# A change to a kernel

A Trainium2 kernel in Tile for eight cores. Each change is traced through the code before it is run; then its result is given, and at the end why.

## The inputs

From the reference program:

~~~python
D_MODEL = 2048
BATCH = 1
SEQ = 256
DEPTH = 2
N_META = 16
EPS = 1e-6
NEG = -1e30
ATT_BLOCK = 128
SWA_HEADS = 16
SWA_KV_HEADS = 4
SWA_HEAD_DIM = 64
SWA_WINDOW = 128
MLA_HEADS = 16
MLA_Q_RANK = 512
MLA_KV_RANK = 256
MLA_NOPE_DIM = 64
MLA_ROPE_DIM = 32
MLA_V_DIM = 64
ROPE_THETA = 10000.0
REC_EXPAND = 128
REC_HEADS = D_MODEL // REC_EXPAND
REC_VDIM = D_MODEL // REC_HEADS
REC_CHUNK = 64
D_FF = 5632
CONV_WIDTH = 3
N_ATT_LAYERS = (DEPTH + 1) // 2
N_REC_LAYERS = DEPTH // 2
SWA_Q = SWA_HEADS * SWA_HEAD_DIM
SWA_KV = SWA_KV_HEADS * SWA_HEAD_DIM
ATT_IN = SWA_Q + 2 * SWA_KV + MLA_Q_RANK + MLA_KV_RANK + MLA_ROPE_DIM
ATT_OUT = SWA_Q + MLA_HEADS * MLA_V_DIM
REC_K = REC_HEADS * REC_EXPAND
REC_V = REC_HEADS * REC_VDIM
REC_IN = 2 * REC_K + 2 * REC_V
kernel_name = 'hybrid_swa_mla_hgrn2_convffn_meta'
_drawn_inputs = setup_float32
def setup_float32(seed: int = 0) -> dict:
    key = jax.random.key(0)
    ks = jax.random.split(key, 24)
    f32 = jnp.float32
    def w(k, shape, fan_in):
        return jax.random.normal(k, shape, f32) * (fan_in ** -0.5)
    def gain(k, shape):
        return 1.0 + 0.02 * jax.random.normal(k, shape, f32)
    NA, NR = N_ATT_LAYERS, N_REC_LAYERS
    return {
        'x': jax.random.normal(ks[0], (BATCH, SEQ, D_MODEL), f32),
        'meta_tokens': jax.random.normal(ks[1], (N_META, D_MODEL), f32),
        'mix_norm': gain(ks[2], (DEPTH, D_MODEL)),
        'ffn_norm': gain(ks[3], (DEPTH, D_MODEL)),
        'final_norm': gain(ks[4], (D_MODEL,)),
        'att_w_in': w(ks[5], (NA, D_MODEL, ATT_IN), D_MODEL),
        'att_sinks': 0.5 * jax.random.normal(ks[6], (NA, SWA_HEADS), f32),
        'mla_q_norm': gain(ks[7], (NA, MLA_Q_RANK)),
        'mla_w_uq': w(ks[8], (NA, MLA_Q_RANK, MLA_HEADS * (MLA_NOPE_DIM + MLA_ROPE_DIM)), MLA_Q_RANK),
        'mla_kv_norm': gain(ks[9], (NA, MLA_KV_RANK)),
        'mla_w_ukv': w(ks[10], (NA, MLA_KV_RANK, MLA_HEADS * (MLA_NOPE_DIM + MLA_V_DIM)), MLA_KV_RANK),
        'att_w_out': w(ks[11], (NA, ATT_OUT, D_MODEL), ATT_OUT),
        'rec_w_in': w(ks[12], (NR, D_MODEL, REC_IN), D_MODEL),
        'rec_lower_bounds': jax.random.normal(ks[13], (NR, REC_K), f32),
        'rec_out_norm': gain(ks[14], (NR, REC_VDIM)),
        'rec_w_out': w(ks[15], (NR, REC_V, D_MODEL), REC_V),
        'ffn_w_up': w(ks[16], (DEPTH, D_MODEL, D_FF), D_MODEL),
        'ffn_w_gate': w(ks[17], (DEPTH, D_MODEL, D_FF), D_MODEL),
        'ffn_conv_w': w(ks[18], (DEPTH, CONV_WIDTH, D_FF), CONV_WIDTH),
        'ffn_conv_b': 0.01 * jax.random.normal(ks[19], (DEPTH, D_FF), f32),
        'ffn_w_down': w(ks[20], (DEPTH, D_FF, D_MODEL), D_FF),
    }
def setup_float32(seed=0):
    import zlib
    import numpy as np
    out = dict(_drawn_inputs(seed))
    spreads = {}
    factors = {'mix_norm': 3.524,
     'final_norm': 8.204,
     'att_sinks': 64.0,
     'mla_q_norm': 8.0,
     'mla_kv_norm': 8.0,
     'rec_out_norm': 18.172,
     'ffn_conv_b': 39.971,
     'ffn_norm': 8.0}
    for name, (base, spread) in spreads.items():
        noise = np.random.default_rng([zlib.crc32(name.encode()), seed]).standard_normal(out[name].shape)
        drawn = base * np.exp(spread * noise) if base else spread * noise
        out[name] = jnp.asarray(drawn.astype(out[name].dtype))
    for name, factor in factors.items():
        out[name] = (out[name] * factor).astype(out[name].dtype)
    return out
def setup_inputs():
    return {k: jnp.asarray(v).astype(jnp.bfloat16) for k, v in setup_float32(0).items()}
~~~

## The kernel

This version passes the check below. Parts that the changes do not touch are left out, as marked.

~~~python
import numpy as np
import ml_dtypes
import concourse.bass as bass
from concourse import mybir
A = mybir.AluOpType
F = mybir.ActivationFunctionType
X = mybir.AxisListType.X
BF, F16, F32, I32 = mybir.dt.bfloat16, mybir.dt.float16, mybir.dt.float32, mybir.dt.int32
CORES = ("core_a", "core_b", "hbm")
EPS = 1e-6
D = 2048
# ... lines 12 to 19 stand in the diff
        "x": (None, None, CORES),
        "meta_tokens": (None, CORES),
        "mix_norm": (None, CORES),
        "ffn_norm": (None, CORES),
        "final_norm": (CORES,),
        "att_w_in": (None, CORES, None),
# ... lines 26 to 38 left out
def _consts16():
# ... lines 40 to 49 left out
    swa = np.where((d >= 0) & (d < 128), 0.0, -60000.0)
    mla = np.where(d >= 0, 0.0, -60000.0)
    for nm, m in (("swa", swa), ("mla", mla)):
# ... lines 53 to 64 left out
def _consts32():
# ... lines 66 to 68 left out
    sn = np.concatenate([-sin, sin], 0)
# ... lines 70 to 77 left out
def _pack(parts, dt):
    off, cols, o = {}, [], 0
    for n, a in parts.items():
        off[n] = (o, a.shape[1])
        cols.append(a)
        o += a.shape[1]
    return np.ascontiguousarray(np.concatenate(cols, 1).astype(dt)), off
def kernel(tc, ins, outs):
    nc = tc.nc
    V, S, P, T = nc.vector, nc.scalar, nc.gpsimd, nc.tensor
    out = outs[0]
    G = [list(range(8))]
# ... lines 90 to 99 stand in the diff
    pe = early.__enter__()
    pz = tc.sbuf_pool(name="s1p", bufs=1)
    pz_ = pz
    pz = pz.__enter__()
    def mm():
        return pm.tile([128, 512], F32, name="mm", tag="mm")
# ... lines 106 to 121 stand in the diff
    b16, ob = _pack(pk16b, np.float16)
    rot, selm = _consts32()
    dA, dB = nc.inline_tensor(a16, name="c16a"), nc.inline_tensor(b16, name="c16b")
    dR, dS = nc.inline_tensor(rot, name="crot"), nc.inline_tensor(selm, name="csel")
    dbf = nc.inline_tensor(np.eye(128).astype(ml_dtypes.bfloat16), name="cbf")
    xA = pz.tile([72, 2, 256], BF, name="xA")
    xB = pz.tile([128, 256], BF, name="xB")
    identb = pp.tile([128, 128], BF, name="identb")
    graw = pz.tile([5, 256], BF, name="graw")
    w1 = [pz.tile([128, 2336], BF, name=f"w1{c}") for c in range(2)]
    t16a = pp.tile([128, a16.shape[1]], F16, name="t16a")
    t16b = pp.tile([128, b16.shape[1]], F16, name="t16b")
    rott = pe.tile([128, 544], F32, name="rott")
    sel = pe.tile([16, 256], F32, name="sel")
    lraw = pe.tile([128, 1], BF, name="lraw")
    sraw = pe.tile([128, 2], BF, name="sraw")
    wuq_raw = pe.tile([128, 4, 192], BF, name="wuq_raw")
# ... lines 139 to 145 stand in the diff
    nc.scalar.dma_start(out=identb[:], in_=dbf[:, :])
# ... lines 147 to 155 stand in the diff
        ld(out=lraw[16 * a:16 * a + 16, :], in_=ins[src][0].rearrange("(q a) -> a q", a=w)[a % 4].rearrange("(q o) -> q o", o=1))
    ld(out=rott[64:128, :], in_=dR[:, :])
    ld(out=sel[:], in_=dS[:, :])
    ld(out=sraw[:], in_=ins["att_sinks"][0:1, :].broadcast_to([128, 2]))
    ld(out=t16b[:], in_=dB[:, :])
    ld(out=wuq_raw[:], in_=ins["mla_w_uq"][0].rearrange("(p a) n -> p a n", a=4))
    ld(out=wukv[:], in_=ins["mla_w_ukv"][0].rearrange("(p a) n -> p a n", a=2))
    ld(out=cwraw[0:6, :], in_=ins["ffn_conv_w"].rearrange("l i p -> (l i) p"))
    ld(out=cwraw[6:8, :], in_=ins["ffn_conv_b"][:, :])
    ld(out=oraw[:], in_=ins["rec_out_norm"].rearrange("a p -> p a"))
# ... lines 166 to 171 stand in the diff
    P.memset(onesb[:], 1.0)
    P.memset(ones16[:], 1.0)
    P.memset(ones32[:], 1.0)
    for k, v in enumerate((EPS, EPS / (YS * YS), CLAMP)):
        P.memset(cst[:, k:k + 1], v)
    eps1, epsy, clamp = (cst[:, k:k + 1] for k in range(3))
    gains = pp.tile([128, 2, 5], F32, name="gains")
    gsc = pp.tile([128, 2, 5], F32, name="gsc")
# ... lines 180 to 190 left out
    wuq = pe.tile([128, 4, 2, 128], BF, name="wuq")
    wukk = pe.tile([128, 2, 128], BF, name="wukk")
# ... lines 193 to 204 left out
        ps = tp(BF)
# ... lines 206 to 210 left out
    N = [h[1] for h in HALVES]
# ... lines 212 to 218 left out
    og = [[sh(pp, [128, 8, N[i]], F16, f"og{i}_{k}") for k in range(2)] for i in range(2)]
    actg = [[sh(pp, [128, 8 if j < 5 else 4, N[i]], F16, f"act{i}_{j}") for j in range(6)] for i in range(2)]
    zd = [[sh(pe, [128, 8, N[i]], F16, f"zd{i}_{k}") for k in range(3)] for i in range(2)]
    latg = [sh(pe, [128, 6, N[i]], F16, f"latg{i}") for i in range(2)]
# ... lines 223 to 225 left out
    with tc.collective(replica_groups=G, shared_outs=[t[:] for t in shared], sems=NSEM) as cc:
        nsem = [0]
        def send(dst, src, acq, **how):
            sem = cc.sems[nsem[0]]
            nsem[0] += 1
            inc = cc.remote_dma_broadcast_einops(dst, src, remote_sem=sem, **how)
# ... lines 232 to 235 left out
        def rows_to_rstd(i, g8, scale, eps, name, lo=0):
# ... lines 237 to 242 left out
        def sigmoid(dst, x, t):
            S.activation(t, x, F.Relu, bias=clamp[0:dst.shape[0], :])
            S.activation(t, t, F.Exp, bias=clamp[0:dst.shape[0], :], scale=-1.0)
            S.activation(t, t, F.Ln, bias=1.0)
            S.activation(dst, t, F.Exp, scale=-1.0)
        def send_ss(pool, i, sq, k, lo=0):
            n = N[i] - lo
            ps = tp()
            for c in range(2):
                T.matmul(ps[0:1, 0:n], onesb[:, 0:1], sq[:, c, :], start=c == 0, stop=c == 1)
# ... lines 253 to 259 stand in the diff
            for c in range(2):
                for k, (q0, qn) in enumerate(tiles):
                    src = xA[:, k, 128 * c:128 * c + 128] if i == 0 else xB[:, 128 * c:128 * c + 128]
                    T.transpose(pv[:, c, q0 - t0:q0 - t0 + qn], src, identb[0:qn, 0:qn])
            h1 = pz.tile([128, 2, n], F16, name=f"h1{i}")
            for c in range(2):
                V.tensor_scalar(h1[:, c, :], pv[:, c, :], gains[:, c, 0:1], None, A.mult)
# ... lines 267 to 273 stand in the diff
            zr = pz.tile([128, n], F16, name=f"zr{i}")
            def group(lts, evict):
                ps = mm()
                for k, lt in enumerate(lts):
                    for c in range(2):
                        T.matmul(ps[:, k * n:k * n + n], lt(c), h1[:, c, :], start=c == 0, stop=c == 1)
                evict(ps[:, 0:len(lts) * n].rearrange("p (k t) -> p k t", t=n))
            def lat(a):
                o, w = (1536, 4) if a < 4 else (2048, 2)
                return lambda c: w1[c][:, o + a % 4:o + 128 * w:w]
            if i == 0:
                for c in range(2):
                    V.tensor_copy(wkv[c][:].rearrange("p (j s d) -> p j s d", j=4, s=2),
# ... lines 287 to 292 stand in the diff
            V.tensor_copy(zr[96:128, :], ps[96:128, 0:n])
            send(zd[i][2][0:96], zl[:], zd[i][2][:], rearrange="R (S q) a t -> S (a q) R t", sizes={"q": 16})
            for j0 in range(0, 4, 2):
                def ev(p, j0=j0):
                    for s2 in range(2):
                        dst = zkv[:].rearrange("p (j s) t -> p j s t", s=2)[:, j0:j0 + 2, s2, :]
# ... lines 299 to 309 stand in the diff
            for c in range(2):
                h = hs[i][:, c, lo:]
                if scale == 1.0:
# ... lines 313 to 316 left out
            sq = pp.tile([128, 2, n], BF, name="sq", tag=f"sq{i}")
            S.activation(sq[:], hs[i][:, :, lo:], F.Square)
            return y, sq
# ... lines 320 to 329 stand in the diff
            for c in range(2):
# ... lines 331 to 353 stand in the diff
        abuf = [pp.tile([128, 274], F16, name=f"abuf{j}") for j in range(6)]
        for j in range(6):
            P.memset(abuf[j][:, 0:2], 0.0)
        def ffn_up(l, i, ssk):
            lo = 14 if l == 1 and i == 0 else 0
            t0, nl = HALVES[i][0] + lo, N[i] - lo
            la = 2 if lo else 0
            n = nl - la
            r16 = rows_to_rstd(i, ssg[i][ssk], 1.0 / (D * YS * YS), epsy, f"r16_{l}{i}", lo)
            hv = hview(i, lo)
# ... lines 364 to 371 stand in the diff
                        T.matmul(dst, wf(k), hv[:, k // 2, k % 2, la:], start=k == 0, stop=k == 15)
                if j < 5:
                    def col(s_):
                        if j < 2:
                            return lambda k: wa[l][k // 8][:, k % 8, s_, 128 * j:128 * j + 128]
                        o = 512 * s_ + 128 * (j - 2)
                        return lambda k: wb[l][k // 4][:, k % 4, o:o + 128]
                    gate, up = ps[:, 0:nl], ps[:, 256:256 + n]
                    run(gate, col(1))
                    run(up, col(0), la)
                else:
                    run(ps[:, 0:nl], lambda k: wb[l][k // 4][:, k % 4, 384:512])
                    gate, up = ps[64:128, 0:nl], ps[0:64, la:nl]
                rg = r16[0:m, :] if j < 5 else r16[64:128, :]
                a = abuf[j]
# ... lines 387 to 393 stand in the diff
                V.scalar_tensor_tensor(c1[0:m, :], a[0:m, 1 + b0:1 + b0 + n], tap(1), c1[0:m, :], A.mult, A.add)
                V.scalar_tensor_tensor(c1[0:m, :], a[0:m, b0:b0 + n], tap(0), c1[0:m, :], A.mult, A.add)
                V.tensor_tensor(w[0:m, :], w[0:m, :], c1[0:m, :], A.mult)
                sg = pp.tile([128, n], F32, name="sg", tag="sg", bufs=3)
                sigmoid(sg[0:m, :], c1[0:m, :], c1[0:m, :])
                ac = pp.tile([128, n], F16, name="ac", tag="ac", bufs=6)
                V.tensor_tensor(ac[0:m, :], w[0:m, :], sg[0:m, :], A.mult)
                dst = actg[i][j][:, :, 0:n]
# ... lines 402 to 405 left out
        def ffn_down(l, i, gi, ssk):
            lo = 16 if l == 1 and i == 0 else 0
            n = N[i] - lo
            pss = [mm(), mm()]
            for c in range(2):
                for j in range(6):
                    nr = 8 if j < 5 else 4
                    for r in range(nr):
                        T.matmul(pss[c][:, 0:n], wdn[l][j][:, r, 128 * c:128 * c + 128], actg[i][j][:, r, 0:n],
# ... lines 415 to 444 stand in the diff
        vs = pt_.tile([128, 3, 64], F16, name="vs")
        vm = pt_.tile([128, 3, 128], F16, name="vm")
        qm = [[pt_.tile([128, N[i]], F16, name=f"qm{i}{h}") for h in range(2)] for i in range(2)]
        km = [pt_.tile([128, 272], F16, name=f"km{h}") for h in range(2)]
        def redsum(dst, src, rows, lhsT):
            for r in range(8):
                T.matmul(dst, lhsT, src[rows, r, :], start=r == 0, stop=r == 7)
# ... lines 452 to 457 stand in the diff
            c32t = pt_.tile([128, n], F32, name=f"c32{i}")
            V.tensor_tensor(c32t[0:96, :], psl[0:96, 0:n], rstd[0:96, :], A.mult)
            lsq = pt_.tile([128, n], F16, name=f"lsq{i}")
            cg = pt_.tile([128, n], F16, name=f"cg{i}")
# ... lines 462 to 480 stand in the diff
                    T.matmul(psr[64:96, s_ * n:s_ * n + n], C16[w][96:128, :], zd[i][2][96:128, r, :],
                             start=r == 0, stop=r == 7, tile_position=(96, 64))
            ra = pt_.tile([128, n], F32, name=f"ra{i}")
            rb = pt_.tile([128, n], F32, name=f"rb{i}")
            V.tensor_tensor(ra[64:96, :], psr[64:96, 0:n], rott[64:96, t0:t0 + n], A.mult)
            V.tensor_tensor(rb[64:96, :], psr[64:96, n:2 * n], rott[64:96, 272 + t0:272 + t0 + n], A.mult)
# ... lines 487 to 533 stand in the diff
                    S.activation(es[0:qn, h:c:2], nm_[0:qn, h:c:2], F.Exp, bias=sink[0:qn, h:h + 1])
# ... lines 535 to 549 stand in the diff
            ptv = pst[:, 0:nkt * 2 * n].rearrange("p (k h q) -> p k h q", k=nkt, h=2)
            for kt in range(nkt):
                k0, kn = KT[kt]
                for h in range(2):
                    for k in range(nq):
                        T.transpose(ptv[0:kn, kt, h, qn * k:qn * k + qn], pw[:, k, h, k0:k0 + kn], id16[0:qn, 0:qn])
# ... lines 556 to 561 stand in the diff
                    T.matmul(pob[64 * h:64 * h + 64, 0:n], vals(h, kt, kn), PT[0:kn, kt, h, :], start=kt == 0, stop=kt == nkt - 1)
# ... lines 563 to 573 stand in the diff
            c = len(tiles)
            ps = tp()
            for s_ in range(2):
                T.matmul(ps[:, s_ * n:s_ * n + n], sel[:, 128 * s_:128 * s_ + 128], lssg[i][:], start=True, stop=True)
            rq = pt_.tile([128, 2, n], F32, name=f"rqk{i}")
            rms(rq[:], ps[:, 0:2 * n].rearrange("p (s t) -> p s t", s=2), 1.0, eps1)
            ps = tp()
            for k, (q0, _) in enumerate(tiles):
# ... lines 582 to 636 stand in the diff
        ffn_load_up(1)
        ffn_down(0, 0, 1, 2)
        ffn_down(0, 1, 1, 2)
        ffn_load_down(1)
        RT = (((0, 16), (16, 128)), ((0, 128),))
        q16 = [pr.tile([128, 2, N[i]], F16, name=f"q16_{i}") for i in range(2)]
        k16 = [pr.tile([128, 2, N[i]], F16, name=f"k16_{i}") for i in range(2)]
        Fd = [pr.tile([128, 2, N[i]], F32, name=f"Fd{i}") for i in range(2)]
# ... lines 645 to 654 left out
        def rec_in(i, ssk):
            n = N[i]
            r16 = rows_to_rstd(i, ssg[i][ssk], 1.0 / (D * YS * YS), epsy, f"rr_{i}")
            rb = r16[:].rearrange("p (o t) -> p o t", o=1).broadcast_to([128, 2, n])
            for s_ in (1, 0, 2, 3):
# ... lines 660 to 664 left out
                pv = ps[:, 0:2 * n].rearrange("p (h t) -> p h t", h=2)
                if s_ == 2:
                    V.tensor_tensor(iT[i][:], pv, rb, A.mult)
                    for h in range(2):
                        pz = tp(F16)
# ... lines 670 to 682 left out
        def rec_core(i):
            n = N[i]
            b0 = 16 if i == 0 else 0
            lv = tp()[:, 0:384].rearrange("p (l h t) -> p l h t", l=6, h=2)
            l0 = tp()[0:16, 0:160].rearrange("p (l h t) -> p l h t", l=5, h=2) if i == 0 else None
            A_ = am[i]
# ... lines 689 to 696 left out
                return pr.tile([128, 2, n], F16, name="X", tag=f"X{i}", bufs=3)
            diag(0, q16[i], k16[i])
            Fi, Gi = Fd[i], Gd[i]
            for li, hh in enumerate((1, 2, 4, 8, 16, 32, 64)):
                lo = 0 if hh <= 8 else b0
# ... lines 702 to 704 left out
                Xt = xtile()
# ... lines 706 to 711 left out
                if hh <= 16:
                    diag(li + 1, Xt, Xt)
                    if i == 0 and hh == 8:
                        t0_ = pr.tile([16, 5, 2, 16], F16, name="t0_")
                        V.tensor_tensor(t0_[:], l0, lev[0:16, 0:5, :, 0:16].broadcast_to([16, 5, 2, 16]), A.mult)
                        a0 = pr.tile([16, 2, 16], F32, name="a0")
                        V.tensor_reduce(a0[:], t0_[:].rearrange("p l h t -> p h t l"), X, A.add)
# ... lines 719 to 731 stand in the diff
            V.tensor_reduce(al[:], tl[:].rearrange("p l h t -> p h t l"), X, A.add)
            for b in range(4):
                c = slice(32 * b, 32 * b + 32)
                (S.copy if b % 2 else V.tensor_copy)(A_[c, :, c], al[c, :, :])
            Xt = xtile()
            cross = []
            if i == 0:
                V.tensor_tensor(Xt[:, :, 16:144], q16[0][:, :, 16:144], Fi[:, :, 16:144], A.mult)
                V.tensor_tensor(Xt[:, :, 0:16], k16[0][:, :, 0:16], Gi[:, :, 0:16], A.mult)
                cross.append((Xt, 0, 16, 16, 0))
                V.tensor_tensor(kA[:, :, 0:16], Xt[:, :, 0:16], Fi[:, :, 143:144].broadcast_to([128, 2, 16]), A.mult)
                V.tensor_tensor(kA[:, :, 16:144], k16[0][:, :, 16:144], Gi[:, :, 16:144], A.mult)
# ... lines 744 to 756 stand in the diff
                if i == 0:
                    T.matmul(po[:, h * n:h * n + 16], vr[0:16, h, 0, :], am0[:, h, :], start=True, stop=True)
                dst = po[:, h * n + b0:h * n + b0 + 128]
                for z, (vi, sn, a) in enumerate(cm):
                    T.matmul(dst, vr[0:sn, h, vi, :], a[0:sn, h, :], start=z == 0, stop=False)
                T.matmul(dst, vr[:, h, 2 * i + (1 if i == 0 else 0), :], A_[:, h, :], start=False, stop=True)
            lo = 14 if i == 0 else 0
            w = n - lo
            pov = po[:, 0:2 * n].rearrange("p (h t) -> p h t", h=2)[:, :, lo:]
            sq = pr.tile([128, 2, w], BF, name="osq", tag=f"osq{i}")
            S.activation(sq[:], pov, F.Square)
            ps = tp()
            T.matmul(ps[:, 0:2 * w], onesb[:], sq[:].rearrange("p h t -> p (h t)"), start=True, stop=True)
            gr = pr.tile([128, 2, w], F32, name="gr", tag=f"gr{i}")
            rms(gr[:], ps[:, 0:2 * w].rearrange("p (h t) -> p h t", h=2), 1.0 / 128, eps1)
            V.scalar_tensor_tensor(gr[:], gr[:], ogain[:], sgg[i][:, :, lo:], A.mult, A.mult)
            oo = pr.tile([128, 2, w], F16, name="oo", tag=f"oo{i}")
            for h in range(2):
                V.tensor_tensor(oo[:, h, :], pov[:, h, :], gr[:, h, :], A.mult)
# ... lines 776 to 785 stand in the diff
        rec_proj(1)
        ffn_up(1, 1, 3)
        def final(i, y):
            lo = N[i] - 128
            ps = tp(F16)
            for c in range(2):
                T.transpose(ps[:, 128 * c:128 * c + 128], y[:, c, :], id16)
# ... lines 793 to 801 left out
            for k in range(2):
                r_ = slice(4 * k, 4 * k + 4)
                if k:
                    S.mul(ob_[:, r_, :], gv[:, r_, :], rc[:])
                else:
                    V.tensor_scalar(ob_[:, r_, :], gv[:, r_, :], rc[:], None, A.mult)
                nc.sync.dma_start(out=out[0, 128 * i:128 * i + 128, 1024 * k:1024 * k + 1024].rearrange("t (r f) -> t r f", r=4),
# ... lines 809 to 815 stand in the diff
~~~

## The check

Each version is built for the chip and then run in the instruction-level simulator with its race detector on. The run must end, and the outputs must be finite and agree with the reference within bounds. A version can fail by a data race, a semaphore race, a deadlock, NaN or inf, wrong values, a read of memory that it has not written, or a refusal by the build. The simulator fills memory that was never written with NaN and refuses most reads of bytes that still belong to an earlier tile. Tile gives a tile its slot at its first write; tiles of one tag take their slots in the order in which the code first writes them, while other ready work may be reordered; a deadlock over slots is found when the kernel is built.

## Change 1, to the kernel above

~~~diff
--- before.py
+++ after.py
@@ -12,8 +12,8 @@
 HALVES = ((0, 144, ((0, 72), (72, 72))), (144, 128, ((144, 128),)))
 KT = ((0, 72), (72, 72), (144, 128))
 YS = 16.0
-DEPTH = 3
 AS = 64.0
+WARM = 44
 CLAMP = 40.0
 def input_shard_spec():
     return {
@@ -90,10 +90,8 @@
     pid = nc.sync.partition_id()
     persist = tc.sbuf_pool(name="persist", bufs=1)
     pp = persist.__enter__()
-    psmm = tc.psum_pool(name="psmm", bufs=4)
+    psmm = tc.psum_pool(name="psmm", bufs=6)
     pm = psmm.__enter__()
-    psatt = tc.psum_pool(name="psatt", bufs=1)
-    pa = psatt.__enter__()
     pstp = tc.psum_pool(name="pstp", bufs=2)
     pt = pstp.__enter__()
     early = tc.sbuf_pool(name="early", bufs=1)
@@ -106,16 +104,24 @@
     def tp(dt=F32):
         return pt.tile([128, 512 if dt == F32 else 1024], dt, name="tp", tag="tp")
     wdmas = []
-    def wload(dst, src):
-        d = nc.sync.dma_start(out=dst, in_=src)
-        if len(wdmas) >= DEPTH:
+    ld = nc.sync.dma_start
+    def wload(dst, src, depth=3, after=None):
+        d = ld(out=dst, in_=src)
+        dep = after if after is not None else wdmas[-depth].ins if len(wdmas) >= depth else None
+        if dep is not None:
             tc.add_manual_dep(
-                d.ins, wdmas[-DEPTH].ins.name,
+                d.ins, dep.name,
                 mybir.DependencyInfo(mybir.DependencyClass.Sync, mybir.DependencyReason.DATA),
                 reason="keep the DMA queues shallow for the exchanges",
             )
         wdmas.append(d)
         return d
+    def queue_after(ins, other):
+        tc.add_manual_dep(
+            ins.ins, other.ins.name,
+            mybir.DependencyInfo(mybir.DependencyClass.NoSync, mybir.DependencyReason.DATA),
+            reason="its data comes late",
+        )
     S.preload_act_table_set("natural_log_exp_and_others")
     pk16a, pk16b = _consts16()
     a16, oa = _pack(pk16a, np.float16)
@@ -139,7 +145,6 @@
     wukv = pe.tile([128, 2, 256], BF, name="wukv")
     cwraw = pe.tile([8, 704], BF, name="cwraw")
     oraw = pp.tile([128, 1], BF, name="oraw")
-    ld = nc.sync.dma_start
     ld(out=xA[0:16, 0, :], in_=ins["meta_tokens"][:, :])
     ld(out=xA[16:72, 0, :], in_=ins["x"][0, 0:56, :])
     ld(out=xA[:, 1, :], in_=ins["x"][0, 56:128, :])
@@ -147,9 +152,9 @@
     nc.scalar.dma_start(out=graw[0:2, :], in_=ins["mix_norm"][:, :])
     nc.scalar.dma_start(out=graw[2:4, :], in_=ins["ffn_norm"][:, :])
     nc.scalar.dma_start(out=graw[4:5, :], in_=ins["final_norm"].rearrange("(o p) -> o p", o=1))
+    ld(out=xB[:], in_=ins["x"][0, 128:256, :])
     for c in range(2):
-        wload(w1[c][:], ins["att_w_in"][0, 128 * c:128 * c + 128, :])
-    ld(out=xB[:], in_=ins["x"][0, 128:256, :])
+        ld(out=w1[c][:], in_=ins["att_w_in"][0, 128 * c:128 * c + 128, :])
     ld(out=t16a[:], in_=dA[:, :])
     for a in range(6):
         src, w = ("mla_q_norm", 4) if a < 4 else ("mla_kv_norm", 2)
@@ -166,6 +171,11 @@
     C16 = {n: t16a[:, o:o + w] for n, (o, w) in oa.items()} | {n: t16b[:, o:o + w] for n, (o, w) in ob.items()}
     id16 = C16["ident"]
     onesb = pp.tile([128, 128], BF, name="onesb")
+    warm = pz.tile([128, 128], BF, name="warm")
+    P.memset(warm[:], 0.0)
+    wps = mm()
+    for _ in range(WARM):
+        T.matmul(wps[:, 0:128], warm[:], warm[:], start=True, stop=True)
     ones16 = pp.tile([128, 64], F16, name="ones16")
     ones32 = pp.tile([8, 128], F32, name="ones32")
     cst = pp.tile([128, 3], F32, name="cst")
@@ -253,7 +263,8 @@
             row = pool.tile([1, n], F32, name="ssrow", tag=f"ssrow{i}", bufs=2)
             V.tensor_copy(row[:], ps[0:1, 0:n])
             send(ssg[i][k][:, lo:], row[:], ssg[i][k][:], repeat="R p t -> S (R p) t")
-        def s1(i):
+        s1st = {}
+        def s1a(i):
             t0, n, tiles = HALVES[i]
             ps = tp(BF)
             pv = ps[:, 0:2 * n].rearrange("p (c t) -> p c t", c=2)
@@ -267,7 +278,10 @@
             S.copy(hs[i][:], pv)
             sq = pz.tile([128, 2, n], BF, name=f"sq1{i}")
             S.activation(sq[:], pv, F.Square)
-            send_ss(pz, i, sq, 0)
+            s1st[i] = h1, sq
+        def s1b(i):
+            t0, n, tiles = HALVES[i]
+            h1, sq = s1st[i]
             zq = pz.tile([128, 8, n], F16, name=f"zq{i}")
             zkv = pz.tile([128, 8, n], F16, name=f"zkv{i}")
             zl = pz.tile([128, 6, n], F16, name=f"zl{i}")
@@ -287,6 +301,7 @@
                                   w1[c][:, 1024:1536].rearrange("p (s j d) -> p j s d", s=2, j=4))
             group([lat(a) for a in range(0, 3)], lambda p: V.tensor_copy(zl[:, 0:3, :], p))
             group([lat(a) for a in range(3, 6)], lambda p: S.copy(zl[:, 3:6, :], p))
+            send_ss(pz, i, sq, 0)
             ps = mm()
             for c in range(2):
                 T.matmul(ps[96:128, 0:n], w1[c][:, 2304:2336], h1[:, c, :], start=c == 0, stop=c == 1)
@@ -299,11 +314,13 @@
                         (S.copy if s2 else V.tensor_copy)(dst, p)
                 group([lambda c, j=j: wkv[c][:, 128 * j:128 * j + 128] for j in range(j0, j0 + 2)], ev)
             send(zd[i][1][:], zkv[:], zd[i][1][:], rearrange="R p S t -> S p R t")
+            lastev = []
             for g, (a, b) in enumerate(((0, 3), (3, 6), (6, 8))):
                 group([lambda c, k=k: w1[c][:, 128 * k:128 * k + 128] for k in range(a, b)],
-                      lambda p, a=a, b=b, g=g: (S.copy if g % 2 else V.tensor_copy)(zq[:, a:b, :], p))
+                      lambda p, a=a, b=b, g=g: lastev.append((S.copy if g % 2 else V.tensor_copy)(zq[:, a:b, :], p)))
             send(zd[i][0][:], zq[:], zd[i][0][:], rearrange="R p S t -> S p R t")
             send(zd[i][2][96:128], zr[96:128, :], zd[i][2][:], repeat="R p t -> S p R t")
+            return lastev[-1]
         def residual(i, pss, scale, gi, ssk, lo=0):
             n = N[i] - lo
             y = pp.tile([128, 2, n], F16, name="y", tag=f"y{i}")
@@ -320,10 +337,9 @@
         def hview(i, lo):
             n = N[i] - lo
             return hg[i][:].rearrange("p r c t -> p (r c t)")[:, 0:16 * n].rearrange("p (r c t) -> p r c t", r=8, c=2)
-        def ship(i, y, sq, ssk, lo=0):
+        def ship(i, y, lo=0):
             send(hview(i, lo).rearrange("p r c t -> p r (c t)"), y[:].rearrange("p c t -> p (c t)"), hg[i][:],
                  repeat="R p f -> S p R f")
-            send_ss(pp, i, sq, ssk, lo)
         def proj(i, w, srcs, gi, ssk, lo=0):
             n = N[i] - lo
             pss = [mm(), mm()]
@@ -331,23 +347,30 @@
                 for z, (k, s_) in enumerate(srcs):
                     T.matmul(pss[c][:, 0:n], w[k // 8][:, k % 8, 128 * c:128 * c + 128], s_, start=z == 0, stop=z == 15)
             y, sq = residual(i, pss, 1.0, gi, ssk, lo)
-            ship(i, y, sq, ssk, lo)
+            ship(i, y, lo)
+            return lambda: send_ss(pp, i, sq, ssk, lo)
         wa, wb, wdn = {}, {}, {}
-        def ffn_load_up(l):
+        def ffn_load_up(l, depth=3):
             wa[l] = [pp.tile([128, 8, 2, 256], BF, name=f"wa{l}{k}", tag=f"wa{k}") for k in range(2)]
             wb[l] = [pp.tile([128, 4, 960], BF, name=f"wb{l}{k}", tag=f"wb{k}") for k in range(4)]
             w = [ins[nm][l].rearrange("(c p) n -> p c n", p=128) for nm in ("ffn_w_up", "ffn_w_gate")]
             for s_ in (1, 0):
-                for k in range(2):
-                    wload(wa[l][k][:, :, s_, :], w[s_][:, 8 * k:8 * k + 8, 0:256])
-            for s_ in (1, 0):
                 for k in range(4):
-                    wload(wb[l][k][:, :, 512 * s_:512 * s_ + 448], w[s_][:, 4 * k:4 * k + 4, 256:704])
+                    wload(wa[l][k // 2][:, 4 * (k % 2):4 * (k % 2) + 4, s_, :], w[s_][:, 4 * k:4 * k + 4, 0:256], depth)
+            for k in range(4):
+                for s_ in (1, 0):
+                    wload(wb[l][k][:, :, 512 * s_:512 * s_ + 448], w[s_][:, 4 * k:4 * k + 4, 256:704], depth)
+        def ffn_copy(l, after=None):
+            for k in range(4):
+                c = V.tensor_copy(wb[l][k][:, :, 448:512], wb[l][k][:, :, 896:960])
+                if after is not None:
+                    queue_after(c, after)
         def ffn_load_down(l):
             wdn[l] = [pp.tile([128, 8 if j < 5 else 4, 256], BF, name=f"wd{l}{j}", tag=f"wd{j}") for j in range(6)]
             dv = ins["ffn_w_down"][l].rearrange("(r i) n -> r i n", r=8)
             for j in range(5):
-                wload(wdn[l][j][:], dv[:, 128 * j:128 * j + 128, :].rearrange("r p n -> p r n"))
+                for k in range(2):
+                    wload(wdn[l][j][:, 4 * k:4 * k + 4, :], dv[4 * k:4 * k + 4, 128 * j:128 * j + 128, :].rearrange("r p n -> p r n"))
             dl = dv[:, 640:704, :].rearrange("r (a p) n -> a r p n", a=4)
             for a in range(4):
                 ld(out=wdn[l][5][:, a, :], in_=dl[a])
@@ -364,8 +387,7 @@
             for j in range(6):
                 m = 128 if j < 5 else 64
                 if j == 4 and i == 0:
-                    for k in range(4):
-                        V.tensor_copy(wb[l][k][:, :, 448:512], wb[l][k][:, :, 896:960])
+                    ffn_copy(l, last_w)
                 ps = mm()
                 def run(dst, wf, la=0):
                     for k in range(16):
@@ -387,7 +409,7 @@
                 tap = lambda k: cw[0:m, j, 3 * l + k:3 * l + k + 1]
                 V.tensor_tensor(a[0:m, 2 + t0:2 + t0 + nl], gate, rg, A.mult)
                 w = pp.tile([128, n], F32, name="w", tag="w", bufs=3)
-                V.scalar_tensor_tensor(w[0:m, :], up, 1.0 / AS, r16[0:m, la:], A.mult, A.mult)
+                last_w = V.scalar_tensor_tensor(w[0:m, :], up, 1.0 / AS, r16[0:m, la:], A.mult, A.mult)
                 c1 = pp.tile([128, n], F32, name="c1", tag="c1", bufs=3)
                 b0 = t0 + la
                 S.activation(c1[0:m, :], a[0:m, 2 + b0:2 + b0 + n], F.Identity, bias=cw[0:m, j, 6 + l:7 + l], scale=tap(2))
@@ -415,30 +437,37 @@
                                  start=j == 0 and r == 0, stop=j == 5 and r == nr - 1)
             y, sq = residual(i, pss, AS, gi, ssk, lo)
             if l == 0:
-                ship(i, y, sq, ssk)
-            else:
-                send_ss(pp, i, sq, ssk, lo)
+                ship(i, y)
+            send_ss(pp, i, sq, ssk, lo)
             return y
         lsel = pe.tile([128, 2], F16, name="lsel")
         V.memset(lsel[0:96, :], 0.0)
         V.memset(lsel[0:64, 0:1], 1.0)
         V.memset(lsel[64:96, 1:2], 1.0)
-        s1(0)
-        s1(1)
+        everything = {mybir.EngineType.PE, mybir.EngineType.Activation, mybir.EngineType.DVE, mybir.EngineType.Pool}
+        order = tc.manual_schedule(engines=everything)
+        order.__enter__()
+        s1a(0)
+        s1a(1)
+        s1b(0)
+        first_load = s1b(1)
         small_consts()
         mla_weights()
         late_consts()
         pz_.__exit__(None, None, None)
         attp = tc.sbuf_pool(name="attp", bufs=1)
         pt_ = attp.__enter__()
-        def split_load(pool, nm, src):
+        def split_load(pool, nm, src, depth=3):
             w = [pool.tile([128, 8, 256], BF, name=f"{nm}{k}") for k in range(2)]
-            for k in range(2):
-                wload(w[k][:], src[1024 * k:1024 * k + 1024, :].rearrange("(c p) n -> p c n", p=128))
+            for k in range(4):
+                wload(w[k // 2][:, 4 * (k % 2):4 * (k % 2) + 4, :], src[512 * k:512 * k + 512, :].rearrange("(c p) n -> p c n", p=128), depth)
             return w
-        ffn_load_up(0)
-        wout = split_load(pt_, "wout", ins["att_w_out"][0])
-        ffn_load_down(0)
+        wout = split_load(pt_, "wout", ins["att_w_out"][0], 2)
+        tc.add_manual_dep(
+            wdmas[0].ins, first_load.ins.name,
+            mybir.DependencyInfo(mybir.DependencyClass.Sync, mybir.DependencyReason.DATA), reason="the first exchange goes ahead",
+        )
+        ffn_load_up(0, 2)
         qs = [[pt_.tile([64, N[i]], F16, name=f"qs{i}{h}") for h in range(2)] for i in range(2)]
         ks = pt_.tile([64, 272], F16, name="ks")
         vT = [pt_.tile([128, N[i]], F16, name=f"vT{i}") for i in range(2)]
@@ -452,6 +481,7 @@
         def s2(i):
             t0, n, tiles = HALVES[i]
             rstd = rows_to_rstd(i, ssg[i][0], 1.0 / D, eps1, f"r1_{i}")
+            yield
             full = slice(0, 128)
             psl = mm()
             redsum(psl[0:96, 0:n], zd[i][2], slice(0, 96), id16[0:96, 0:96])
@@ -462,19 +492,30 @@
             V.tensor_scalar(cg[0:96, :], c32t[0:96, :], lgain[0:96, :], None, A.mult)
             send(latg[i][:], cg[0:96, :], latg[i][:], repeat="R (a q) t -> S (R q) a t", sizes={"q": 16})
             S.activation(lsq[0:96, :], c32t[0:96, :], F.Square)
+            yield
+            pskv = mm()
+            redsum(pskv[:, 0:n], zd[i][1], full, id16)
+            V.tensor_tensor(ks[0:64, t0:t0 + n], pskv[0:64, 0:n], rstd[0:64, :], A.mult)
+            V.tensor_tensor(vT[i][64:128, :], pskv[64:128, 0:n], rstd[64:128, :], A.mult)
+            yield
             ps = tp()
             T.matmul(ps[0:2, 0:n], lsel[0:96, :], lsq[0:96, :], start=True, stop=True)
             row = pt_.tile([2, n], F32, name=f"lrow{i}")
             V.tensor_copy(row[:], ps[0:2, 0:n])
             send(lssg[i][:], row[:], lssg[i][:], repeat="R p t -> S (R p) t")
-            pskv = mm()
-            redsum(pskv[:, 0:n], zd[i][1], full, id16)
-            V.tensor_tensor(ks[0:64, t0:t0 + n], pskv[0:64, 0:n], rstd[0:64, :], A.mult)
-            V.tensor_tensor(vT[i][64:128, :], pskv[64:128, 0:n], rstd[64:128, :], A.mult)
+            yield
             psq = mm()
             redsum(psq[:, 0:n], zd[i][0], full, id16)
             for h in range(2):
                 V.scalar_tensor_tensor(qs[i][h][:], psq[64 * h:64 * h + 64, 0:n], 0.125, rstd[64 * h:64 * h + 64, :], A.mult, A.mult)
+            yield
+            for k, (q0, qn) in enumerate(KT):
+                if not (t0 <= q0 < t0 + n):
+                    continue
+                pv = tp(F16)
+                T.transpose(pv[0:qn, 0:64], vT[i][64:128, q0 - t0:q0 - t0 + qn], id16[64:128, 64:128])
+                S.copy(vs[0:qn, k, :], pv[0:qn, 0:64])
+            yield
             psr = mm()
             for s_, w in ((0, "idk"), (1, "perm")):
                 for r in range(8):
@@ -487,47 +528,42 @@
             V.tensor_tensor(ra[64:96, :], ra[64:96, :], rb[64:96, :], A.add)
             for h in range(2):
                 V.tensor_tensor(km[h][64:96, t0:t0 + n], ra[64:96, :], rstd[64:96, :], A.mult)
-            for k, (q0, qn) in enumerate(KT):
-                if not (t0 <= q0 < t0 + n):
-                    continue
-                pv = tp(F16)
-                T.transpose(pv[0:qn, 0:64], vT[i][64:128, q0 - t0:q0 - t0 + qn], id16[64:128, 64:128])
-                S.copy(vs[0:qn, k, :], pv[0:qn, 0:64])
+            yield
         def attend(i, nm, lhs, rhs, vals, sinks, o):
             t0, n, tiles = HALVES[i]
             nk = t0 + n
             qn = tiles[0][1]
             nq = len(tiles)
-            ps = pa.tile([128, 2, 512], F32, name="att", tag="att")
             mask = C16[nm + "AB"[i]]
-            if i == 0:
-                sv = ps[0:72, :, 0:288].rearrange("p a (h k) -> p a h k", h=2)
-                for k in range(2):
-                    for h in range(2):
-                        T.matmul(sv[:, k, h, :], C16["big"][0:72, 0:72], mask[0:72, 144 * k:144 * k + 144], start=True, stop=False)
-                        T.matmul(sv[:, k, h, :], lhs(h, 72 * k, 72), rhs(h, nk), start=False, stop=True)
-            else:
-                sv = ps[:, :, 0:272].rearrange("p (a h) k -> p a h k", a=1)
-                for h in range(2):
-                    T.matmul(sv[:, 0, h, :], C16["big"], mask, start=True, stop=False)
-                    T.matmul(sv[:, 0, h, :], lhs(h, 0, 128), rhs(h, nk), start=False, stop=True)
-            sv3 = ps[0:72, :, 0:288].rearrange("p a (h k) -> p a h k", h=2) if i == 0 else ps[:, :, 0:272]
+            nz = 2 * nq
+            sv = []
             u = nm + str(i)
             nm_ = pt_.tile([128, 4], F32, name="nm" + u)
+            for a in range(2):
+                ps = mm()
+                if i == 0:
+                    pv = ps[0:72, 0:288].rearrange("p (h k) -> p h k", h=2)
+                    ent = [(a, h, pv[:, h, :], C16["big"][0:72, 0:72], mask[0:72, 144 * a:144 * a + 144]) for h in range(2)]
+                    red, dst = pv, nm_[0:72, 2 * a:2 * a + 2]
+                else:
+                    ent = [(0, a, ps[:, 0:272], C16["big"], mask)]
+                    red, dst = ps[:, 0:272], nm_[:, a:a + 1]
+                for k, h, d_, bg, mk in ent:
+                    T.matmul(d_, bg, mk, start=True, stop=False)
+                    T.matmul(d_, lhs(h, qn * k, qn), rhs(h, nk), start=False, stop=True)
+                    sv.append((k, h, d_))
+                V.tensor_reduce(dst, red, X, A.max, negate=True)
             sm = pt_.tile([128, 4], F32, name="sm" + u)
             c = 2 * nq
-            nmv = nm_[0:qn, 0:c]
-            nmx = nmv.rearrange("p (a h) -> p a h", h=2) if i == 0 else nmv
-            V.tensor_reduce(nmx, sv3, X, A.max, negate=True)
             if sinks:
                 for k in range(nq):
                     V.tensor_tensor(nm_[0:qn, 2 * k:2 * k + 2], nm_[0:qn, 2 * k:2 * k + 2], nsink[0:qn, :], A.min)
+            yield
             Pt = pt_.tile([128, 2 * 2 * 144], F16, name="P" + u)
             pw = Pt[0:qn, 0:c * nk].rearrange("p (a h k) -> p a h k", a=nq, h=2)
-            for k in range(nq):
-                for h in range(2):
-                    z = 2 * k + h
-                    S.activation(pw[:, k, h, :], sv[:, k, h, :], F.Exp, bias=nm_[0:qn, z:z + 1], accum_out=sm[0:qn, z:z + 1])
+            for k, h, d_ in sv:
+                z = 2 * k + h
+                S.activation(pw[:, k, h, :], d_, F.Exp, bias=nm_[0:qn, z:z + 1], accum_out=sm[0:qn, z:z + 1])
             if sinks:
                 es = pt_.tile([128, 4], F32, name="es" + u)
                 for h in range(2):
@@ -535,15 +571,9 @@
                 V.tensor_tensor(sm[0:qn, 0:c], sm[0:qn, 0:c], es[0:qn, 0:c], A.add)
             V.reciprocal(sm[0:qn, 0:c], sm[0:qn, 0:c])
             dg = pt_.tile([128, 4, 128], F16, name="dg" + u)
-            pob = mm()
-            for k in range(nq):
-                for h in range(2):
-                    z = 2 * k + h
-                    V.tensor_scalar(dg[0:qn, z, 0:qn], id16[0:qn, 0:qn], sm[0:qn, z:z + 1], None, A.mult)
-                    T.matmul(pob[64 * h:64 * h + 64, 256 + qn * k:256 + qn * k + qn], ones16[0:qn, :], dg[0:qn, z, 0:qn],
-                             start=True, stop=True)
-            rs = pt_.tile([128, n], F32, name="rs" + u)
-            S.copy(rs[:], pob[:, 256:256 + n])
+            for z in range(c):
+                V.tensor_scalar(dg[0:qn, z, 0:qn], id16[0:qn, 0:qn], sm[0:qn, z:z + 1], None, A.mult)
+            yield
             nkt = 2 if i == 0 else 3
             PT = pt_.tile([128, nkt, 2, n], F16, name="PT" + u)
             pst = tp(F16)
@@ -556,6 +586,14 @@
             V.tensor_copy(PT[0:72, 0:2], ptv[0:72, 0:2])
             if i == 1:
                 S.copy(PT[:, 2], ptv[:, 2])
+            pob = mm()
+            for k in range(nq):
+                for h in range(2):
+                    T.matmul(pob[64 * h:64 * h + 64, 256 + qn * k:256 + qn * k + qn], ones16[0:qn, :], dg[0:qn, 2 * k + h, 0:qn],
+                             start=True, stop=True)
+            rs = pt_.tile([128, n], F32, name="rs" + u)
+            S.copy(rs[:], pob[:, 256:256 + n])
+            yield
             for h in range(2):
                 for kt in range(nkt):
                     kn = KT[kt][1]
@@ -563,11 +601,12 @@
             V.tensor_tensor(o[:], pob[:, 0:n], rs[:], A.mult)
         osb = [[pt_.tile([128, N[i]], F16, name=f"o{i}{k}") for k in range(2)] for i in range(2)]
         def s3_swa(i):
-            attend(i, "swa",
+            yield from attend(i, "swa",
                    lambda h, q0, qn: qs[i][h][:, q0:q0 + qn],
                    lambda h, nk: ks[:, 0:nk],
                    lambda h, kt, kn: vs[0:kn, kt, :], True, osb[i][0])
             send(og[i][0][:], osb[i][0][:], og[i][0][:], repeat="R p t -> S p R t")
+            yield
         def s3_lat(i):
             t0, n, tiles = HALVES[i]
             qn = tiles[0][1]
@@ -582,55 +621,69 @@
                 T.matmul(ps[0:qn, k:k + 1], lssg[i][:, q0 - t0:q0 - t0 + qn], sel[:, 128:129], start=True, stop=True)
             y = pt_.tile([128, 2], F32, name=f"rkc{i}")
             rms(y[0:qn, 0:c], ps[0:qn, 0:c], 1.0, eps1[0:qn, :])
+            pqs = []
+            for h in range(2):
+                pq = mm()
+                for a in range(4):
+                    T.matmul(pq[:, 0:n], wuq[:, a, h, :], latg[i][:, a, :], start=a == 0, stop=a == 3)
+                pqs.append(pq)
+            pk = mm()
+            for a in range(2):
+                T.matmul(pk[:, 0:n], wukk[:, a, :], latg[i][:, 4 + a, :], start=a == 0, stop=a == 1)
+            wk = wukv[:].rearrange("p a (h s d) -> p a s h d", h=2, s=2)
+            for k, (q0, _) in enumerate(tiles):
+                for a in range(2):
+                    T.matmul(pk[0:qn, 256 + 128 * k:384 + 128 * k], latg[i][:, 4 + a, q0 - t0:q0 - t0 + qn], wk[:, a, 1],
+                             start=a == 0, stop=a == 1)
+            yield
             sc = 96.0 ** -0.5
             csq = pt_.tile([128, n], F32, name=f"csq{i}")
             V.scalar_tensor_tensor(csq[64:128, :], rq[64:128, 0, :], sc, rott[64:128, t0:t0 + n], A.mult, A.mult)
             for h in range(2):
-                pq = mm()
-                for a in range(4):
-                    T.matmul(pq[:, 0:n], wuq[:, a, h, :], latg[i][:, a, :], start=a == 0, stop=a == 3)
-                V.scalar_tensor_tensor(qm[i][h][0:64, :], pq[0:64, 0:n], sc, rq[0:64, 0, :], A.mult, A.mult)
+                V.tensor_tensor(km[h][0:64, t0:t0 + n], pk[64 * h:64 * h + 64, 0:n], rq[64 * h:64 * h + 64, 1, :], A.mult)
+            for h, pq in enumerate(pqs):
                 ta = pt_.tile([128, n], F32, name=f"ta{i}{h}")
                 tb = pt_.tile([128, n], F32, name=f"tb{i}{h}")
                 V.tensor_tensor(ta[64:96, :], pq[64:96, 0:n], csq[64:96, :], A.mult)
                 V.tensor_tensor(tb[64:96, :], pq[96:128, 0:n], csq[96:128, :], A.mult)
+                V.scalar_tensor_tensor(qm[i][h][0:64, :], pq[0:64, 0:n], sc, rq[0:64, 0, :], A.mult, A.mult)
                 V.tensor_tensor(qm[i][h][64:96, :], ta[64:96, :], tb[64:96, :], A.add)
-            wk = wukv[:].rearrange("p a (h s d) -> p a s h d", h=2, s=2)
-            pk = mm()
-            for a in range(2):
-                T.matmul(pk[:, 0:n], wukk[:, a, :], latg[i][:, 4 + a, :], start=a == 0, stop=a == 1)
-            for h in range(2):
-                V.tensor_tensor(km[h][0:64, t0:t0 + n], pk[64 * h:64 * h + 64, 0:n], rq[64 * h:64 * h + 64, 1, :], A.mult)
-            for k, (q0, _) in enumerate(tiles):
-                pv = mm()
-                for a in range(2):
-                    T.matmul(pv[0:qn, 0:128], latg[i][:, 4 + a, q0 - t0:q0 - t0 + qn], wk[:, a, 1], start=a == 0, stop=a == 1)
-                S.mul(vm[0:qn, 2 * i + k, :], pv[0:qn, 0:128], y[0:qn, k:k + 1])
+            for k in range(c):
+                S.mul(vm[0:qn, 2 * i + k, :], pk[0:qn, 256 + 128 * k:384 + 128 * k], y[0:qn, k:k + 1])
+            yield
         def s3_mla(i):
-            attend(i, "mla",
+            yield from attend(i, "mla",
                    lambda h, q0, qn: qm[i][h][0:96, q0:q0 + qn],
                    lambda h, nk: km[h][0:96, 0:nk],
                    lambda h, kt, kn: vm[0:kn, kt, 64 * h:64 * h + 64], False, osb[i][1])
             send(og[i][1][:], osb[i][1][:], og[i][1][:], repeat="R p t -> S p R t")
-        s2(0)
-        s3_swa(0)
-        s2(1)
-        s3_lat(0)
-        s3_mla(0)
-        s3_swa(1)
-        s3_lat(1)
-        s3_mla(1)
-        for i in range(2):
-            proj(i, wout, [(k, og[i][k // 8][:, k % 8, :]) for k in range(16)], 2, 1)
+            yield
+        gens = {f"{nm}{i}": f(i) for nm, f in (("S", s2), ("W", s3_swa), ("L", s3_lat), ("M", s3_mla)) for i in range(2)}
+        def att_proj(i):
+            return proj(i, wout, [(k, og[i][k // 8][:, k % 8, :]) for k in range(16)], 2, 1)
+        def go(steps):
+            for g in steps.split():
+                next(gens[g])
+        go("S0 S0 S0 S0 S0 S0 W0 S1 S1 L0 S1 S1 S0 L0 W0 M0 W0 S1 M0 W0 S1 W1 M0 S1 L1 M0 L1 W1 M1 W1 M1 W1")
+        p0 = att_proj(0)
+        go("M1")
+        p0()
+        go("M1")
+        p1 = att_proj(1)
+        p1()
+        order.__exit__(None, None, None)
+        order = tc.manual_schedule(engines={mybir.EngineType.Pool})
+        order.__enter__()
         attp.__exit__(None, None, None)
         early.__exit__(None, None, None)
         recp = tc.sbuf_pool(name="recp", bufs=1)
         pr = recp.__enter__()
+        ffn_load_down(0)
         wri = [pr.tile([128, 16, 256], BF, name=f"wri{s_}") for s_ in range(4)]
         rw = ins["rec_w_in"][0].rearrange("(c p) (s n) -> s p c n", p=128, s=4)
         for s_ in (1, 0, 2, 3):
-            for k in range(2):
-                wload(wri[s_][:, 8 * k:8 * k + 8, :], rw[s_][:, 8 * k:8 * k + 8, bass.ds(pid * 256, 256)])
+            for k in range(4):
+                wload(wri[s_][:, 4 * k:4 * k + 4, :], rw[s_][:, 4 * k:4 * k + 4, bass.ds(pid * 256, 256)])
         ffn_up(0, 0, 1)
         ffn_up(0, 1, 1)
         wro = split_load(pr, "wro", ins["rec_w_out"][0])
@@ -719,13 +772,13 @@
                         am0 = pr.tile([16, 2, 16], F16, name="headatt")
                         V.tensor_copy(am0[:], a0[:])
                     continue
-                ps = pa.tile([128, 2, 512], F32, name="att", tag="att")
+                ps = mm()
                 for h in range(2):
                     for s0 in range(0, 128, 2 * hh):
-                        T.matmul(ps[s0:s0 + hh, 0, hh * h:hh * h + hh], Xt[:, h, b0 + s0:b0 + s0 + hh],
+                        T.matmul(ps[s0:s0 + hh, hh * h:hh * h + hh], Xt[:, h, b0 + s0:b0 + s0 + hh],
                                  Xt[:, h, b0 + s0 + hh:b0 + s0 + 2 * hh], start=True, stop=True)
                 for s0 in range(0, 128, 2 * hh):
-                    S.copy(A_[s0:s0 + hh, :, s0 + hh:s0 + 2 * hh], ps[s0:s0 + hh, 0, 0:2 * hh].rearrange("p (h t) -> p h t", h=2))
+                    S.copy(A_[s0:s0 + hh, :, s0 + hh:s0 + 2 * hh], ps[s0:s0 + hh, 0:2 * hh].rearrange("p (h t) -> p h t", h=2))
             tl = pr.tile([128, 6, 2, 32], F16, name="tl", tag=f"tl{i}")
             V.tensor_tensor(tl[:], lv, lev.broadcast_to([128, 6, 2, 32]), A.mult)
             al = pr.tile([128, 2, 32], F32, name="al", tag=f"al{i}")
@@ -744,13 +797,13 @@
             else:
                 V.tensor_tensor(Xt[:], q16[1][:], Fi[:], A.mult)
                 cross += [(kA, 0, 16, 0, 0), (kA, 16, 128, 0, 1)]
-            ps = pa.tile([128, 2, 512], F32, name="att", tag="att")
+            ps = mm()
             cm = []
             for z, (kx, s0, sn, q0, vi) in enumerate(cross):
                 for h in range(2):
-                    T.matmul(ps[0:sn, z, 128 * h:128 * h + 128], kx[:, h, s0:s0 + sn], Xt[:, h, q0:q0 + 128], start=True, stop=True)
+                    T.matmul(ps[0:sn, 256 * z + 128 * h:256 * z + 128 * h + 128], kx[:, h, s0:s0 + sn], Xt[:, h, q0:q0 + 128], start=True, stop=True)
                 a = pr.tile([128, 2, 128], F16, name="ac_", tag=f"ac_{i}{z}")
-                S.copy(a[0:sn], ps[0:sn, z, 0:256].rearrange("p (h t) -> p h t", h=2))
+                S.copy(a[0:sn], ps[0:sn, 256 * z:256 * z + 256].rearrange("p (h t) -> p h t", h=2))
                 cm.append((vi, sn, a))
             po = mm()
             for h in range(2):
@@ -776,10 +829,10 @@
                 send(og[i][h][:, :, 0:w], oo[:, h, :], og[i][h][:], repeat="R p t -> S p R t")
         def rec_proj(i):
             lo = 14 if i == 0 else 0
-            proj(i, wro, [(k, og[i][k % 2][:, k // 2, 0:N[i] - lo]) for k in (*range(0, 16, 2), *range(1, 16, 2))], 3, 3, lo)
+            proj(i, wro, [(k, og[i][k % 2][:, k // 2, 0:N[i] - lo]) for k in (*range(0, 16, 2), *range(1, 16, 2))], 3, 3, lo)()
         rec_in(0, 2)
+        rec_core(0)
         rec_in(1, 2)
-        rec_core(0)
         rec_proj(0)
         rec_core(1)
         ffn_up(1, 0, 3)
@@ -809,7 +862,8 @@
                                   in_=ob_[:, r_, :])
         final(0, ffn_down(1, 0, 4, 4))
         final(1, ffn_down(1, 1, 4, 4))
+        order.__exit__(None, None, None)
         assert nsem[0] <= NSEM, nsem[0]
     recp.__exit__(None, None, None)
-    for p in (pstp, psatt, psmm, persist):
+    for p in (pstp, psmm, persist):
         p.__exit__(None, None, None)
~~~

### Trace

1. Hunks in order.
   - `DEPTH` goes; `WARM = 44` comes.
   - `psatt` goes (one `[128, 2, 512]` F32 tile, 2 banks) and `psmm` grows from 4 to 6.
   - `wload` gains `depth` and `after`; `queue_after` adds a NoSync edge.
   - The `w1` loads become plain `ld`.
   - 44 warm matmuls write a `mm` tile.
   - `s1` is split into `s1a` and `s1b`; `send_ss` moves.
   - `ship` no longer sends the sum; `proj` returns a closure for it.
   - Weight loads are cut finer, and `ffn_copy` is factored out.
   - Manual order covers PE, Activation, DVE and Pool through attention, then Pool only.
   - `s2`, `attend` and `s3_*` become generators driven by `go`.
   - `attend` scores and the rec cross levels use `mm()`; `pk` also holds the values.
   - `ffn_load_down(0)` moves later; `rec_core(0)` goes before `rec_in(1)`.

2. PSUM total. Before: 4 + 2 + 2 = 8 banks. After: 6 + 2 = 8. The Trainium skill gives 8 banks of 2 KiB per partition, so it fits exactly. All three printed `pa.tile` uses are replaced.

3. Warm-up. `P.memset(warm[:], 0.0)` precedes the matmuls that read `warm`, 128 bf16 columns. `mm()` is defined above. Nobody reads `wps`, so its slot frees after the 44th matmul. Closed.

4. Loads: does the finer cut cover every byte?
   - `wa[l][k // 2][:, 4 * (k % 2):4 * (k % 2) + 4, s_, :]`, k = 0..3: tiles 0,0,1,1, chunks 0:4, 4:8, 0:4, 4:8, against source chunks 0:4, 4:8, 8:12, 12:16.
   - `split_load`: rows 512k, 4 chunks of 128, same destinations.
   - `wdn`: r 0:4 and 4:8 for j < 5; j = 5 is unchanged.
   - `wri`: chunks 4k:4k+4 over 16.
   
   All covered.

5. Load ordering: can a DMA edge close a cycle? `wdmas[0]` is now wout's first piece, because w1 bypasses `wload` and `split_load` runs before `ffn_load_up(0, 2)`. It waits on `first_load`, which is `lastev[-1]`: three appends, g = 2, a `V.tensor_copy`. That copy needs `w1` and `h1`, whose loads come earlier on the sync queue. wout piece 1 has no edge (`len(wdmas)` is 1 < 2); the edge only paces traffic, and slots and data are tracked separately. Every other edge points backward in code. No cycle.

6. `ffn_copy(l, last_w)`: is `last_w` bound? At i = 0, j = 4 it holds the j = 3 value, a DVE instruction, so the edge stays on one engine and points backward. The copy fills `wb` 448:512 from 896:960; loads fill 0:448 and 512:960. The j = 5 read of 384:512 follows. Bound and complete.

7. Generator counts. `s2` has 7 yields; S0 appears 6 + 1 = 7 times and S1 2 + 2 + 1 + 1 + 1 = 7. `attend` has 3, plus one after the send: W0, M0 and W1 appear 4 times each, M1 2 in the string and 2 alone. L0 and L1 appear twice for 2 yields. No StopIteration, no unfinished tail.

8. Does every consumer follow its producer in the forced order?
   - W0 step 1 needs `qs[0]` and `ks` from S0 steps 5 and 3: six S0 steps precede it. Its last step needs `vs` 0 and 1, from S0 step 6.
   - M0 step 1 needs `km[64:96]` (S0 step 7) and `km[0:64]`, `qm`, `vm` (L0 step 2): the string reads `S0 L0 W0 M0`.
   - W1 step 1 follows S1 step 6, so `qs[1]`, the upper columns of `ks`, and `vs` 2 exist.
   - M1 step 1 follows S1 step 7 and L1 step 2.
   - L0 step 1 follows S0 steps 2 and 4, which send `latg` and `lssg`; L1 follows S1's.
   - `att_proj(0)` follows the last W0 and M0; `att_proj(1)` the last M1 and W1.
   
   In each case all cores issue the send before any core's program reads it, so the exchange cannot wait in a ring.

9. Can the six `mm` slots run out under that order? Live tiles across yields:
   - W0(1): 2. S1(2) peaks at 3, back to 2. L0(1) adds `pqs` and `pk`: 5. S1(3) takes a sixth and frees it. S0(7) `psr` again reaches 6 and frees.
   - L0(2) frees 3: 2. W0(2) frees 2: 0. M0(1): 2. W0(3) `pob`: 3. S1(5) peaks at 4. M0(2) leaves 1; W0(4) leaves 0.
   - W1(1): 2. M0(3): 3. S1(7) peaks at 4. L1(1): 3 + 3 = 6. M0(4) writes its own `pob` and frees it: 5. L1(2): 2. W1(2): 0.
   - M1(1): 2, W1(3): 3, M1(2): 1, W1(4): 0. `att_proj(0)` takes 2; M1(3) takes 1.
   
   The peak is exactly 6. Strict rotation would make S1(3) wait for W0's first tile, which is freed later; Tile allocates from a free pool, so any freed slot serves. The `tp` tiles in these steps are read out inside their own step. No deadlock from slots.

10. `attend` banks. For i = 0 one bank carries h = 0 at columns 0:144 and h = 1 at 144:288. Each is mask `start=True`, then scores `start=False`. By the Trainium skill's PSUM page `first_mm` clears the whole bank's bits, not data; h = 0 is finished when h = 1 starts, and matmuls complete in program order. For i = 1 each head has its own bank. Reduction shapes: `[72, 2, 144]` to `nm_[0:72, 2a:2a+2]`, and `[128, 272]` to one column; index 2k+h matches the Exp loop. Each a writes both matmuls before its reduce. `pob` takes its sums at 256+ as single groups, `rs` is copied, then values at 0:n accumulate kt by kt, with h on separate quadrants. Sound.

11. `pk` sharing. The key group ends before values start at 256:384 and 384:512; the last column is 512, the bank's end. DVE then reads the key columns while ACT reads the value columns of the same bank. The PSUM page warns that two engine reads in one bank and quadrant collide; Tile serializes same-bank pairs of two engines within a tensor, so they are ordered. Operands are legal: DVE takes one PSUM input each, ACT reads PSUM.

12. Rec levels in one bank: hh = 64 uses columns 0:128. Cross: z = 0 at 0:256, z = 1 at 256:512, every group single. The z = 0 ACT copy and the z = 1 matmul share the bank, and are serialized as in step 11. `rec_core(0)` reads `q16[0]`, `k16[0]`, `Fd[0]`, `vr` columns 0 and 1, all half 0; `kA` is made there and read by core 1. Parts of 645–711 are left out, but no printed line in it reads half 1. `lv` and `l0` hold both `tp` slots only up to `t0_` and `tl`, before the next printed `tp()`.

13. Remote reuse. `rec_proj(0)` overwrites `hg[0]` at the peers after receiving their `og[0]`, which they sent after `rec_in(0)` through `sgg`. Half 1 is alike. Sending `og[0]` earlier follows receipt of `hg` built after the peers' projection. The send count is unchanged: each removed `send_ss` from `ship` returns as the closure or in `ffn_down`. Lines 232–235 are left out.

14. SBUF: `warm` adds 256 bytes per partition in a pool that closes; `wdn` keeps its size and only arrives later, while `pp` already takes first tiles there (`w`, `c1`). Growth is negligible.

15. Weighing. No fault follows. The riskiest places are the full six slots at S1(3) and L1(1), closed by the free-pool count of step 9, and the shared `pk` bank, closed by step 11. Residual risk lies in the manual-order interface and the unseen lines. A pass is expected.

Verdict before the run: it passes the check (chance of passing: 82 in 100).

### Result

The version passed the check.

## Why change 1 passed

A near version deadlocked:

~~~text
concourse.bass_interp.DeadlockException: Deadlock detected!
Tile wd15_1948 (needed by I-1959, InstDMACopy from kernel.py::376) is waiting for a slot of tag 'wd5' of pool 'persist' (bufs=1); all of that tag's slots are held by wd05_1086.
Tile mm_849 (needed by I-850, InstMatmult from kernel.py::522) is waiting for a slot of tag 'mm' (without tag= or offset=, a tile's tag is its name) of pool 'psmm' (bufs=6); all of that tag's slots are held by mm_795, mm_799, mm_816, mm_834, mm_839, mm_844.
If the tiles on a line above must be live at the same time, raise bufs= for their tag or give some of them another tag.
[cut]
~~~

From that version to this one:

~~~diff
--- before.py
+++ after.py
@@ -665,5 +665,5 @@
             for g in steps.split():
                 next(gens[g])
-        go("S0 S0 S0 S0 S0 S0 W0 S1 S1 L0 S1 S1 S0 L0 W0 M0 W0 S1 M0 W0 S1 W1 M0 L1 S1 M0 L1 W1 M1 W1 M1 W1")
+        go("S0 S0 S0 S0 S0 S0 W0 S1 S1 L0 S1 S1 S0 L0 W0 M0 W0 S1 M0 W0 S1 W1 M0 S1 L1 M0 L1 W1 M1 W1 M1 W1")
         p0 = att_proj(0)
         go("M1")
~~~

The tightest place is the six-slot tag `mm` under the forced order of `go`. Before the changed stretch, `W1` step 1 holds two score tiles, and `M0` step 3 holds one `pob` across its yield: three live. `L1` step 1 adds two `pq` tiles and `pk`, making six. `S1` step 7 needs one more, `psr`, which it reads out within its own step.

The passing string runs `M0 S1 L1 M0 L1`: `psr` takes a fourth slot and frees it, `L1` fills six, `M0` step 4 reads `pob` (five), and `L1` step 2 frees three (two).

The near string runs `M0 L1 S1 M0 L1`: `psr` is the seventh live tile. Its holders' last readers stand later in the manual order, behind the `psr` matmul or work that depends on it.

The message fits: counted from the hunk headers, line 522 is the `psr` matmul, and its tile `mm_849` waits while six `mm` tiles hold `bufs=6`. The message gives the holders only as numbers, but their spacing matches the code. Tiles 795 and 799 lie one tile, two matmuls and a reduction apart, as the `W1` scores do. Tiles 834, 839 and 844 each stand five before the next, one tile and four matmuls, as the two `pq` and `pk` of `L1` do just before `psr`. That leaves 816 for `M0`'s `pob`. The `wd5` line is likely a consequence: `ffn_down(0, …)`, the reader of the held tile, lies further on.

The deciding rule, from the message and the Tile slot rule, is that a tile waits until a slot of its tag is free.

On a chip. No chip run of this version is shown, and a pass in the simulator leaves that open.

The trace in hindsight. The forecast was right. Step 9 decided it: its count of six after `L1` step 1, with `S1` step 7 already done at a peak of four, agrees with the code and with the near run.

Step 5 is false in "whose loads come earlier on the sync queue": `h1` also needs `identb` and, through `gains` as its shape suggests, `graw`; both are loaded through `nc.scalar.dma_start`. That leaves its no-cycle finding intact.

Step 8 is false in listing `vm` among the needs of `M0` step 1: `attend` reads `vals` only in its fourth step. `L0` step 2 precedes both, so the finding stands.

Steps 12 and 13 rested partly on left-out lines, in `rec_core` and in `send`. The result settles, for the simulator, the doubt about the manual-order interface and step 9's reliance on free slots rather than strict rotation.

To carry over. When generator steps run in a forced order over a shared PSUM tag, count the tiles live across each yield and the temporary tile of each step; swapping two neighbouring steps can push the count past `bufs`.
